# A change to a kernel

A Trainium2 kernel in Tile. Each change is traced through the code before it is run; then its result is given, and at the end why.

## The inputs

From the reference program:

~~~python
D_MODEL = 2048
BATCH = 1
SEQ = 1024
DEPTH = 1
N_MIXERS = 4
MIX_WIDTH = D_MODEL
RMS_EPS = 1e-6
NEG_INF = -1e30
S5_GROUP = 16
S5_GROUPS = MIX_WIDTH // S5_GROUP
S5_STATE = 64
S5_DT_MIN = 1e-3
S5_DT_MAX = 1e-1
DIFF_HEADS = 16
DIFF_HEAD_DIM = MIX_WIDTH // (2 * DIFF_HEADS)
Q_BLOCK = 128
MOBA_HEADS = 16
MOBA_HEAD_DIM = MIX_WIDTH // MOBA_HEADS
MOBA_BLOCK = 256
MOBA_TOPK = 3
MOBA_Q_CHUNK = 16
SWA_Q_HEADS = 32
SWA_KV_HEADS = 4
SWA_HEAD_DIM = MIX_WIDTH // SWA_Q_HEADS
SWA_WINDOW = 128
kernel_name = 'hybrid_s5_diff_moba_swa_trunk'
_drawn_inputs = setup_inputs
def setup_inputs(seed: int = 0) -> dict:
    key = jax.random.key(seed)
    ks = jax.random.split(key, 32)
    f32 = jnp.float32
    d, e = D_MODEL, MIX_WIDTH
    n_a, n_b, n_c, n_d = (_n_layers_of(0), _n_layers_of(1), _n_layers_of(2), _n_layers_of(3))
    g, p, c = S5_GROUPS, S5_STATE, S5_GROUP
    def nrm(k, shape, scale):
        return jax.random.normal(k, shape, f32) * scale
    swa_cols = SWA_Q_HEADS * SWA_HEAD_DIM + 2 * SWA_KV_HEADS * SWA_HEAD_DIM + e
    n_idx = jnp.arange(p, dtype=f32)
    return {
        'x': nrm(ks[0], (BATCH, SEQ, d), 1.0),
        'pre_norm': 1.0 + nrm(ks[1], (DEPTH, d), 0.02),
        'post_norm': 1.0 + nrm(ks[2], (DEPTH, d), 0.02),
        's5_w_in': nrm(ks[3], (n_a, d, 2 * e), d ** -0.5),
        's5_a_re': -0.5 + nrm(ks[4], (n_a, g, p), 0.01),
        's5_a_im': math.pi * n_idx + nrm(ks[5], (n_a, g, p), 0.01),
        's5_log_dt': jax.random.uniform(ks[6], (n_a, g), f32, math.log(S5_DT_MIN), math.log(S5_DT_MAX)),
        's5_b_re': nrm(ks[7], (n_a, g, p, c), (2 * c) ** -0.5),
        's5_b_im': nrm(ks[8], (n_a, g, p, c), (2 * c) ** -0.5),
        's5_c_re': nrm(ks[9], (n_a, g, c, p), 0.5),
        's5_c_im': nrm(ks[10], (n_a, g, c, p), 0.5),
        's5_d': nrm(ks[11], (n_a, e), 1.0),
        's5_w_glu': nrm(ks[12], (n_a, e, e), e ** -0.5),
        's5_b_glu': nrm(ks[13], (n_a, e), 0.01),
        's5_w_out': nrm(ks[14], (n_a, e, d), e ** -0.5),
        'diff_w_in': nrm(ks[15], (n_b, d, 4 * e), d ** -0.5),
        'diff_lq1': nrm(ks[16], (n_b, DIFF_HEAD_DIM), 0.1),
        'diff_lk1': nrm(ks[17], (n_b, DIFF_HEAD_DIM), 0.1),
        'diff_lq2': nrm(ks[18], (n_b, DIFF_HEAD_DIM), 0.1),
        'diff_lk2': nrm(ks[19], (n_b, DIFF_HEAD_DIM), 0.1),
        'diff_subln': 1.0 + nrm(ks[20], (n_b, 2 * DIFF_HEAD_DIM), 0.02),
        'diff_w_out': nrm(ks[21], (n_b, e, d), e ** -0.5),
        'moba_w_in': nrm(ks[22], (n_c, d, 4 * e), d ** -0.5),
        'moba_w_out': nrm(ks[23], (n_c, e, d), e ** -0.5),
        'swa_w_in': nrm(ks[24], (n_d, d, swa_cols), d ** -0.5),
        'swa_sinks': nrm(ks[25], (n_d, SWA_Q_HEADS), 0.5),
        'swa_w_out': nrm(ks[26], (n_d, e, d), e ** -0.5),
    }
def setup_inputs(seed=0):
    import zlib
    import numpy as np
    out = dict(_drawn_inputs(seed))
    spreads = {}
    factors = {'post_norm': 3.904, 's5_a_re': 8.0, 's5_b_glu': 8.0}
    for name, (base, spread) in spreads.items():
        noise = np.random.default_rng([zlib.crc32(name.encode()), seed]).standard_normal(out[name].shape)
        drawn = base * np.exp(spread * noise) if base else spread * noise
        out[name] = jnp.asarray(drawn.astype(out[name].dtype))
    for name, factor in factors.items():
        out[name] = (out[name] * factor).astype(out[name].dtype)
    return out
~~~

## The kernel

This version passes the check below. Parts that the changes do not touch are left out, as marked.

~~~python
import math
from collections import deque
from contextlib import ExitStack
import concourse.bass as bass
import concourse.tile as tile
from concourse import mybir
from concourse._compat import with_exitstack
F32 = mybir.dt.float32
F32R = mybir.dt.float32r
I32 = mybir.dt.int32
AF = mybir.ActivationFunctionType
OP = mybir.AluOpType
AX = mybir.AxisListType
EPS = 1e-6
NS = 8
NK = 128
GC = 16
NP = 64
# ... lines 19 to 45 left out
def _rsqrt(nc, pool, dst, var, tag, n=1, k=1.0, meanwhile=None):
# ... lines 47 to 56 left out
    v.tensor_tensor(dst, r, t, op=OP.mult)
@with_exitstack
def s5_trunk_kernel(ctx: ExitStack, tc: tile.TileContext, x, pre_norm, post_norm, w_in, a_re, a_im,
# ... lines 60 to 63 left out
    KT = D // 128
    G = D // GC
    HB = G // 4
    E2 = 2 * D
    x, out = x[0], out[0]
    w_in, w_glu, w_out = w_in[0], w_glu[0], w_out[0]
    consts = ctx.enter_context(tc.tile_pool(name="consts", bufs=1))
    actp = ctx.enter_context(tc.tile_pool(name="acts", bufs=4 * KT))
    wp = ctx.enter_context(tc.tile_pool(name="weights", bufs=3))
    ev = ctx.enter_context(tc.tile_pool(name="evac", bufs=3))
    ps = ctx.enter_context(tc.tile_pool(name="psum", bufs=4, space=bass.MemoryType.PSUM))
    dram = ctx.enter_context(tc.tile_pool(name="scratch", bufs=1, space=bass.MemoryType.DRAM))
    ctx.enter_context(tc.manual_schedule())
    def bank(tag):
# ... lines 78 to 140 stand in the diff
    cmask = consts.tile([128, GC], F32)
    sgn = consts.tile([128, 1], F32)
    hpi = consts.tile([128, 1], F32)
    nc.gpsimd.iota(kio, pattern=[[1, 128]], base=0, channel_multiplier=-1,
                   allow_small_or_imprecise_dtypes=True)
    v.tensor_scalar(ident, kio, 0.0, None, op0=OP.is_equal)
    nc.gpsimd.iota(kio, pattern=[[1, 128]], base=0, channel_multiplier=0,
                   allow_small_or_imprecise_dtypes=True)
    v.tensor_tensor(cmask, ident[:, 0:16], ident[:, 32:48], op=OP.add)
    v.tensor_tensor(cmask, cmask, ident[:, 64:80], op=OP.add)
    v.tensor_tensor(cmask, cmask, ident[:, 96:112], op=OP.add)
# ... lines 152 to 155 left out
    bhalf = consts.tile([128, KT], F32)
    dcol = consts.tile([128, HB], F32)
    tab2 = consts.tile([128, 3, G // 2], F32)
    tab_d = dram.tile([128, HB, 264], F32, name="tab_d")
# ... lines 160 to 171 stand in the diff
    NQ = KT // 4
    p0 = ExitStack()
    keep = p0.enter_context(tc.tile_pool(name="keep", bufs=1))
    p0s = ExitStack()
    sm = p0s.enter_context(tc.tile_pool(name="small", bufs=1))
    ldt = sm.tile([G, 1], F32, name="ldt")
    lr = sm.tile([G, NP], F32, name="lr")
    li = sm.tile([G, NP], F32, name="li")
    gtmp = sm.tile([2 * KT, 128], F32, name="gtmp")
    dtmp = sm.tile([HB, 4, 32], F32, name="dtmp")
    rstd = sm.tile([128, NS], F32, name="rstd")
    var = sm.tile([128, NS], F32, name="var")
# ... lines 184 to 198 left out
    for t, src in ((ldt, log_dt.rearrange("a g -> g a")), (lr, a_re[0]), (li, a_im[0])):
# ... lines 200 to 203 left out
    for half in range(2):
        for kt in range(KT):
            hT[kt, half] = (actp.tile([128, 512], F32R, name="act"), actp.tile([128, 512], F32R, name="act"))
# ... lines 207 to 213 left out
    sqa = ev.tile([128, 512], F32, name="ev_t", bufs=2)
    sqv = ev.tile([128, 512], F32, name="ev")
    dga = ev.tile([128, 512], F32, name="ev")
# ... lines 217 to 235 left out
    def trans_x(half, kt, bk=None, js=(0, 1, 2, 3)):
        if kt >= KT:
            return
        pb = bank("s") if bk is None else bk
# ... lines 240 to 249 left out
        act.activation(h, pb, AF.Copy, scale=gain[:, kt:kt + 1])
# ... lines 251 to 257 left out
    def small(name):
        return sm.tile([G, NP], F32, name=name)
# ... lines 260 to 349 left out
    for lo_, n in ((1, 1), (2, 2), (4, 4)):
# ... lines 351 to 356 left out
        op(gp.tensor_tensor, pr[:, so], ta[:, :n], tb[:, :n], op=OP.subtract)
# ... lines 358 to 361 left out
    def params(n):
        for _ in range(n):
            if ops:
                ops.popleft()()
    def inv_den():
        v.reciprocal(den, den)
    def vec_gain():
# ... lines 369 to 378 stand in the diff
        v.tensor_copy(dcol, pb[:, :HB])
    x_done = []
    def prep():
        while not x_done:
# ... lines 383 to 386 left out
        big = p1.enter_context(tc.tile_pool(name="prep", bufs=1))
        craw = big.tile([G, GC, 2, NP], F32, name="tabA")
        brw = big.tile([G, 2, NP, GC], F32, name="tabB")
# ... lines 390 to 396 left out
        pb = bank("s")
# ... lines 398 to 404 left out
        for f, p in enumerate((pr, pi)):
            po = pst[:, :, f].rearrange("p h g t -> p t h g")
            for t0 in range(0, 9, 4):
                nt = min(4, 9 - t0)
                pb = bank("s")
# ... lines 410 to 416 left out
        def transposed(src, st, scale):
            o = st.rearrange("p h g c -> p c h g")
            for c0 in range(0, GC, 4):
                pb = bank("s")
# ... lines 421 to 425 left out
        for _ in range(YA):
            yield
        st = big.tile([128, HB, 2, 4, GC], F32, name="st12")
# ... lines 429 to 438 left out
        for c0 in (0, 8):
            sl = slice(c0, c0 + 8)
            for o, a, b, op in ((0, 0, 1, OP.subtract), (1, 1, 0, OP.add)):
                t1 = ev.tile([128, 512], F32, name="ev_t", bufs=2).rearrange("g (c p) -> g c p", c=8)[:G]
                t2 = ev.tile([128, 512], F32, name="ev").rearrange("g (c p) -> g c p", c=8)[:G]
# ... lines 444 to 449 left out
        st = big.tile([128, HB, 4, GC], F32, name="st3")
        for _ in range(YB):
            yield
        for _ in transposed(lambda c: bb[:, c].rearrange("g a p -> g (a p)"), st, 1.0):
            yield
        nc.gpsimd.dma_start(tab_d[:, :, 128:192], st.rearrange("p h g c -> p h (g c)"))
        zpad = ev.tile([128, 128], F32, name="ev_t", bufs=2)
# ... lines 457 to 463 left out
    s5 = None
    S_b = []
    def s5_begin():
        nonlocal s5
        s5 = s5s.enter_context(tc.tile_pool(name="s5", bufs=1))
# ... lines 469 to 474 stand in the diff
        st = {}
        blk, o = divmod(h, 2)
        def tab():
            st["t"] = s5.tile([128, 264], F32, name="tab", bufs=2)
            nc.sync.dma_start(st["t"], tab_d[:, h])
        def tab_in():
            n = G * 2 * NP
            st["P"] = s5.tile([128, 4, 2, NP], F32, name="pw")
            st["B"] = s5.tile([128, 4, 2, NP], F32, name="bb")
            a = pw_d[0, 4 * h]
            nc.sync.dma_start(st["P"].rearrange("p g f n -> p (g f n)"),
                              bass.AP(tensor=a.tensor, offset=a.offset, ap=[[n, 8], [0, GC], [1, 512]]))
            a = bb_d[0, 4 * h]
            nc.sync.dma_start(st["B"].rearrange("p g f n -> p (g f n)"),
                              bass.AP(tensor=a.tensor, offset=a.offset, ap=[[0, 8], [n, GC], [1, 512]]))
        def out_coef(part):
            t = st["t"]
            def cf(i):
                return t[:, 192 + 36 * i:228 + 36 * i].rearrange("p (g t) -> p g t", g=4)[:, :, :, None] \
                    .to_broadcast([128, 4, 9, GC])
            def fld(f):
                return t[:, 64 * f:64 * f + 64].rearrange("p (g c) -> p g c", g=4)[:, :, None, :] \
                    .to_broadcast([128, 4, 9, GC])
            if part == 0:
# ... lines 499 to 505 stand in the diff
        def in_coef(part):
            P, B = st["P"], st["B"]
            shp = [128, 4, 2, NP]
            if part == 0:
                st["wa"] = s5.tile(shp, F32, name="rotcb")
                v.tensor_tensor(st["wa"], P[:, :, 0:1].to_broadcast(shp), B, op=OP.mult)
            elif part == 1:
                st["wb"] = s5.tile(shp, F32, name="rotsb")
                v.tensor_tensor(st["wb"], P[:, :, 1:2].to_broadcast(shp), B, op=OP.mult)
            else:
                W = st["W1"] = s5.tile([128, 4, 2, NP], F32, name="W1", bufs=2)
# ... lines 517 to 543 left out
        def build():
            pb = st["Hp"] = bank("s")
# ... lines 546 to 560 left out
        def load_u():
            st["U"] = s5.tile([128, 4, NK], F32, name="U", bufs=2)
            nc.sync.dma_start(st["U"], u_d[blk].rearrange("s c g k -> (s c) g k")[:, 4 * o:4 * o + 4])
        def chunk_in():
            pb = bank("s")
            pv = st["pv"] = pb.rearrange("p (h i k) -> p h i k", h=2, i=2)
# ... lines 567 to 570 left out
                                  lhsT=st["W1"][:, 2 * i + par, hh],
                                  rhs=st["U"][:, 2 * i + par], start=True, stop=True, tile_position=(0, 64 * par))
        def times(src, which):
# ... lines 574 to 580 stand in the diff
            X = st["X"] = s5.tile(rot, F32, name="rotX")
            for i in range(2):
                r8 = tab2[:, 0, 2 * h + i:2 * h + i + 1].to_broadcast([128, NK])
                for hh in range(2):
                    v.tensor_tensor_scan(X[:, hh, i], r8, st["V"][:, hh, i], 0.0, op0=OP.mult, op1=OP.add)
        def state(par):
            S = S_b[0].rearrange("p (i a) k -> p a i k", a=2)
            n = NK - 1
            sl = slice(64 * par, 64 * par + 64)
            A, B = st["A"], st["B"]
            v.tensor_tensor(S[0:64, par, :, 1:], A[sl, 0, :, :n], B[sl, 1, :, :n], op=OP.subtract)
            v.tensor_tensor(S[64:128, par, :, 1:], A[sl, 1, :, :n], B[sl, 0, :, :n], op=OP.add)
        def output():
            pb = st["y"] = bank("s")
# ... lines 595 to 599 left out
        def gelu(i):
            y = st["y"]
            if i == 0:
                t = st["gt"] = s5.tile([128, 512], F32, name="gel_t")
                act.activation(t, y, AF.Square)
                act.activation(t, t, AF.Copy, scale=C0 * 0.044715, bias=C0)
            elif i == 1:
                v.tensor_tensor(st["gt"], st["gt"], y, op=OP.mult)
# ... lines 608 to 617 stand in the diff
                (22, build, ()), (26, evac, ()), (34, load_u, ()), (44, chunk_in, ()),
# ... lines 619 to 625 stand in the diff
    def plan(start):
        at(start, s5_begin)
# ... lines 628 to 633 stand in the diff
        for _ in range(n):
            if bg[0] is not None and slot[0] >= BG0:
                if next(bg[0], 0) == 0:
                    bg[0] = None
                    plan(slot[0] + 14)
            for f, a in thunks.pop(slot[0], []):
                f(*a)
            slot[0] += 1
    def flush():
        while bg[0] is not None or thunks:
# ... lines 644 to 647 left out
    def begin_piece():
        i = PI[0]
        PI[0] += 1
# ... lines 651 to 685 stand in the diff
        else:
            o = ev.tile([128, 512], F32, name="ev")
            v.scalar_tensor_tensor(o, evw[h], 1.0, p, op0=OP.add, op1=OP.mult)
            (nc.sync if t < 2 * KT - 2 else nc.gpsimd).dma_start(z_d[t - KT][h], o)
# ... lines 690 to 696 left out
    NE = min(7, KT)
    pp0 = {0: bank("d")}
    first = [trans_x(0, k, None if k < 4 else bank("d"), (0, 1)) for k in range(NE)]
    for s in (2, 3):
# ... lines 701 to 704 left out
        if s == 3:
            split_piece(0)
# ... lines 707 to 713 stand in the diff
    for i in range(4 * NQ):
        hook(0, i * KT // (4 * NQ), sq_x, 4 + i // NQ, i % NQ)
# ... lines 716 to 725 left out
    for ui, (t, halves) in enumerate(units):
        pp = {h: bank("d") for h in halves} if ui else pp0
        lastz = ui == len(units) - 1
        for k0 in range(0, KT, 4):
            i = PI[0]
            wh, wl = begin_piece()
            for s in xload.get(i, ()):
                load_x(s)
            for j in range(4):
                kt = k0 + j
                js = slice(j * 128, (j + 1) * 128)
                tg = [(pp[h], hT[kt, h][0], hT[kt, h][1]) for h in halves]
# ... lines 738 to 741 left out
                for o, xh, xl in tg:
                    pe.matmul(o, lhsT=wl[:, js], rhs=xh, start=False, stop=kt == KT - 1)
# ... lines 744 to 747 left out
                for f, a in hooks.get((ui, kt), ()):
                    f(*a)
                if ui == 2 and kt == KT - 1:
                    x_done.append(1)
                advance(len(halves))
# ... lines 753 to 760 stand in the diff
        if KT < 16 or lastz:
            while pending:
                evac_unit(*pending.popleft()[1])
        if ui == len(units) - 2:
# ... lines 765 to 782 stand in the diff
        queue = back if queue is None else queue
        got = {}
        def item(i):
            if i < n:
                got[i] = load(i)
            if i >= lag:
# ... lines 789 to 936 stand in the diff
    def out_scale(h):
        yv = fin.tile([128, 4], F32, name="yv")
# ... lines 939 to 947 stand in the diff
    def out_store(h, s, n, q):
# ... lines 949 to 1011 stand in the diff
            while front:
                front.popleft()()
        while any(g[0] == 0 and g[1] == s for g in gained):
            gain_next()
        yv = fin.tile([128, 1], F32, name="yp", bufs=2)
        y1 = fin.tile([128, 1], F32, name="yq", bufs=2)
# ... lines 1018 to 1020 left out
        Ys = Y[0, s, 1]
        v.tensor_tensor(Ys, pp[s], Ys, op=OP.add)
        j = ev.tile([128, 512], F32, name="ev_t", bufs=2)
# ... lines 1024 to 1034 left out
def kernel(**inputs):
# ... lines 1036 to 1040 left out
    for name in _INS:
        a = np.ascontiguousarray(inputs[name])
        arrays[f"in_{name}_dram"] = a
        args.append(nc.dram_tensor(f"in_{name}_dram", a.shape, mybir.dt.from_np(a.dtype), kind="ExternalInput").ap())
    shape = tuple(inputs['x'].shape)
    args.append(nc.dram_tensor("out_0_dram", shape, F32, kind="ExternalOutput").ap())
# ... lines 1047 to 1050 left out
~~~

## The check

Each version is built for the chip and then run in the instruction-level simulator with its race detector on. The run must end, and the outputs must be finite and agree with the reference within bounds. A version can fail by a data race, a semaphore race, a deadlock, NaN or inf, wrong values, a read of memory that it has not written, or a refusal by the build. The simulator fills memory that was never written with NaN and refuses most reads of bytes that still belong to an earlier tile. Tile gives a tile its slot at its first write; tiles of one tag take their slots in the order in which the code first writes them, while other ready work may be reordered; a deadlock over slots is found when the kernel is built. The race detector takes semaphore waits and drains, with what follows from them, as order. Queue order serves between TensorE's matmuls and transposes, except in the row-tile case below; on another engine it does not order a compute instruction's write after an earlier compute instruction's read, whatever the distance. It also counts as data races, when nothing orders them, two engines on one PSUM bank and 32-partition quadrant, reads included; two matmuls from different row tiles of one tiling mode into one bank and quadrant; and two Pool instructions in which different Q7 cores both read or both write the same 16 partitions, the cores being counted from each operand's start partition. A wait on an engine's compute instruction covers its earlier compute instructions. Most reads of SBUF or PSUM bytes last written under another tensor's name are refused, padding included.

## Change 1, to the kernel above

~~~diff
--- before.py
+++ after.py
@@ -78,63 +78,65 @@
         return ps.tile([128, 512], F32, tag=tag, name="ps_" + tag)
     assert KT == 16
     KH = KT // 2
-    TERMS = {1: ((0, 0), (1, 1), OP.add), 2: ((0, 0),), 3: ((0, 1), (1, 1), OP.subtract),
-             4: ((1, 0), (0, 0), OP.subtract), 5: ((1, 1),), 6: ((0, 0), (0, 1), OP.add),
-             7: ((1, 0), (1, 1), OP.add)}
-    PRODUCTS = (3, 6, 1, 2, 4, 5, 7)
+    WTERM = {1: (1, 1), 2: (2, 1), 3: (2, 2), 4: "T4", 5: "T1", 6: "T2", 7: "T3"}
+    ATERM = {1: "A11", 2: "A12", 3: "S4", 4: "A22", 5: "S1", 6: "S2", 7: "S3"}
+    GLU_ORDER = (1, 6, 7, 4, 5, 3, 2)
+    OUT_ORDER = (5, 1, 6, 7, 4, 3, 2)
     pieces = []
     units = [(0, (0,)), (1, (0,)), (0, (1,)), (1, (1,))] + [(t, (0, 1)) for t in range(2, 2 * KT)]
     for t, _ in units:
         for k0 in range(0, KT, 4):
             pieces.append(("in", t, k0))
-    for n in range(KT // 2):
-        for k0 in range(0, KT, 2):
-            pieces.append(("glu", n, k0))
-    for m in PRODUCTS:
-        for nb in range(2):
-            for kt in range(KH):
-                pieces.append(("out", m, (nb, kt)))
+    for kind, order in (("glu", GLU_ORDER), ("out", OUT_ORDER)):
+        for m in order:
+            for nb in range(2):
+                for kt in range(KH):
+                    pieces.append((kind, m, (nb, kt)))
     last = len(pieces) - KH
     raw_t, hi_t, lo_t = {}, {}, {}
-    def rows_cg(w, kt, c0, cols=512):
-        n = w.shape[1]
-        return bass.AP(tensor=w.tensor, offset=w.offset + kt * 128 * n + c0,
-                       ap=[[n, GC], [GC * n, 8], [1, cols]])
-    def quad(kt, nb, kh, nh):
-        return rows_cg(w_out, KH * kh + kt, 1024 * nh + 512 * nb)
+    late = {}
+    def quad(kind, q, kt, c0, cols=512):
+        r, c = q
+        r0 = (1024 * (r - 1) if kind == "glu" else 1024 * (2 - r)) + 128 * kt
+        c0 += 1024 * (c - 1)
+        return (w_glu if kind == "glu" else w_out)[r0:r0 + 128, c0:c0 + cols]
     def load_piece(i, ahead=False):
         if i >= len(pieces) or i >= last and not ahead:
             return
         kind, a, b = pieces[i]
-        if kind == "out":
-            nb, kt = b
-            r = raw_t[i] = wp.tile([128, 512], F32, name="w_raw", bufs=4)
-            nc.sync.dma_start(r, t_d[a][nb][kt] if a in t_d else quad(kt, nb, *TERMS[a][0]))
-            return
-        r = raw_t[i] = wp.tile([128, 512], F32, name="w_raw", bufs=4)
+        r = raw_t[i] = [wp.tile([128, 512], F32R, name="w_raw", bufs=7)]
+        rf = r[0].bitcast(F32)
         if kind == "in":
             src = w_in[b * 128:(b + 4) * 128, a * 128:(a + 1) * 128].rearrange("(k p) n -> p k n", p=128)
-            nc.sync.dma_start(r.rearrange("p (k n) -> p k n", k=4), src)
+            nc.sync.dma_start(rf.rearrange("p (k n) -> p k n", k=4), src)
+            return
+        nb, kt = b
+        t = WTERM[a]
+        if isinstance(t, tuple):
+            nc.sync.dma_start(rf, quad(kind, t, kt, 512 * nb))
+        elif (kind, t) in t_d:
+            nc.sync.dma_start(rf, t_d[kind, t][kt][:, 512 * nb:512 * nb + 512])
         else:
-            for k in range(2):
-                nc.sync.dma_start(r[:, 256 * k:256 * k + 256], rows_cg(w_glu, b + k, a * 256, 256))
+            nc.sync.dma_start(rf, quad(kind, {"T3": (2, 2), "T4": (2, 1)}[t], kt, 512 * nb))
+            o = late["act2"].tile([128, 512], F32, name="act2")
+            nc.sync.dma_start(o, quad(kind, (1, 2), kt, 512 * nb) if t == "T3" else
+                              t_d[kind, "T2"][kt][:, 512 * nb:512 * nb + 512])
+            r.append(o)
     def split_piece(i):
         if i >= len(pieces) or i not in raw_t:
             return
-        r = raw_t.pop(i)
-        kind = pieces[i][0]
+        l, *more = raw_t.pop(i)
+        lf = l.bitcast(F32)
+        if more:
+            v.tensor_tensor(more[0], lf, more[0], op=OP.subtract)
+            lf = more[0]
+        h = (wp if i < last else actp).tile([128, 512], F32R, name="w_hi" if i < last else "act")
+        act.activation(h, lf, AF.Copy)
         if i >= last:
-            h, l = actp.tile([128, 512], F32R, name="act"), actp.tile([128, 512], F32R, name="act")
-        else:
-            h, l = wp.tile([128, 512], F32R, name="w_hi"), wp.tile([128, 512], F32R, name="w_lo")
-        if kind == "out":
-            rv, hv, lv = r, h, l
-        else:
-            rv = r.rearrange("p (j g c) -> p j c g", j=4, c=GC)
-            hv = h.rearrange("p (j c g) -> p j c g", j=4, c=GC)
-            lv = l.rearrange("p (j c g) -> p j c g", j=4, c=GC)
-        act.activation(hv, rv, AF.Copy)
-        v.tensor_tensor(lv, rv, hv.bitcast(F32), op=OP.subtract)
+            l = actp.tile([128, 512], F32R, name="act")
+        elif pieces[i][0] == "in" or (pieces[i][0], WTERM[pieces[i][1]]) not in t_d:
+            l = wp.tile([128, 512], F32R, name="w_raw", bufs=7)
+        v.tensor_tensor(l, lf, h.bitcast(F32), op=OP.subtract)
         hi_t[i], lo_t[i] = h, l
     ident = consts.tile([128, 128], F32)
     kio = consts.tile([128, 128], F32)
@@ -160,12 +162,12 @@
     pw_d = dram.tile([8, G, 2, NP], F32, name="pw_d")
     bb_d = dram.tile([GC, G, 2, NP], F32, name="bb_d")
     u_d = [dram.tile([NS, GC, 8, NK], F32, name=f"u_d{t}") for t in range(KT)]
-    g_d = [dram.tile([NS, GC, 8, NK], F32, name=f"g_d{t}") for t in range(KT)]
+    g_d = [dram.tile([8, GC, NS, NK], F32, name=f"g_d{t}") for t in range(KT)]
     z_d = [dram.tile([2, 128, 512], F32, name=f"z_d{t}") for t in range(KT)]
-    y_d = [[dram.tile([128, 512], F32, name=f"y_d{h}_{k}") for k in range(KH)] for h in range(2)]
-    s_d = {m: [dram.tile([128, 512], F32, name=f"s_d{m}_{k}") for k in range(KH)] for m in (1, 2, 4, 5, 6, 7)}
-    t_d = {m: [[dram.tile([128, 512], F32, name=f"t_d{m}_{nb}_{kt}") for kt in range(KH)] for nb in range(2)]
-           for m in (1, 3, 4, 6, 7)}
+    t_d = {(kind, t): [dram.tile([128, 1024], F32, name=f"{kind}_{t}_{kt}") for kt in range(KH)]
+           for kind, ts in (("glu", ("T1", "T2", "T3", "T4")), ("out", ("T1", "T2"))) for t in ts}
+    gs_d = {t: [dram.tile([128, 512], F32, name=f"g_{t}_{kt}") for kt in range(KH)] for t in ("S1", "S2")}
+    ys_d = {t: [dram.tile([128, 512], F32, name=f"y_{t}_{kt}") for kt in range(KH)] for t in ATERM.values()}
     NHP = 3
     hp_d = [dram.tile([128, 2, 128], F32, name=f"hp_d{i}") for i in range(NHP)]
     xk = x.rearrange("(k s) d -> s k d", s=NS)
@@ -369,10 +371,9 @@
         pb = bank("s")
         pe.transpose(pb[:, :2 * KT], gtmp, ident[:2 * KT, :2 * KT])
         v.tensor_copy(gain, pb[:, :KT])
-    bperm = sm.tile([2 * KT, 128], F32, name="bperm")
     def vec_rest():
         pb = bank("s")
-        pe.transpose(pb[:, :2 * KT], bperm, ident[:2 * KT, :2 * KT])
+        pe.transpose(pb[:, :2 * KT], gtmp, ident[:2 * KT, :2 * KT])
         v.tensor_scalar(bhalf, pb[:, KT:2 * KT], 0.5, None, op0=OP.mult)
         pb = bank("s")
         pe.transpose(pb[:, :HB], dtmp.rearrange("h j c -> h (j c)"), ident[:HB, :HB])
@@ -469,6 +470,8 @@
         t = s5.tile([128, 4, NK], F32, name="S")
         v.memset(t, 0.0)
         S_b.append(t)
+    def s5_tile():
+        return s5.tile([128, 256], F32, name="wsum", bufs=4)
     C0 = math.sqrt(2.0 / math.pi)
     rot = [128, 2, 2, NK]
     def s5_steps(h):
@@ -499,7 +502,7 @@
                 st["Q"] = s5.tile([128, 4, 9, GC], F32, name="Q", bufs=2)
                 v.tensor_tensor(st["Q"], cf(0), fld(0), op=OP.mult)
             elif part == 1:
-                st["tmp"] = s5.tile([128, 4, 9, GC], F32, name="otmp")
+                st["tmp"] = s5.tile([128, 4, 9, GC], F32, name="otmp", tag="rotV")
                 v.tensor_tensor(st["tmp"], cf(1), fld(1), op=OP.mult)
             else:
                 v.tensor_tensor(st["Q"], st["Q"], st["tmp"], op=OP.add)
@@ -574,7 +577,7 @@
             st["A" if which == "cb" else "B"] = s5.tile(rot, F32, name="rot" + which)
             v.tensor_tensor(st["A" if which == "cb" else "B"], st[src], st[which], op=OP.mult)
         def unrot():
-            V = st["V"] = s5.tile(rot, F32, name="rotV")
+            V = st["V"] = s5.tile(rot, F32, name="rotV", tag="rotV")
             v.tensor_tensor(V[:, 0], st["A"][:, 0], st["B"][:, 1], op=OP.add)
             v.tensor_tensor(V[:, 1], st["A"][:, 1], st["B"][:, 0], op=OP.subtract)
         def scan():
@@ -608,10 +611,10 @@
             elif i == 2:
                 act.activation(st["gt"], st["gt"], AF.Tanh)
             else:
-                g = s5.tile([128, 512], F32, name="gel_g", bufs=2)
+                g = s5.tile([128, 512], F32, name="gel_g")
                 v.scalar_tensor_tensor(g, st["gt"], 1.0, y, op0=OP.add, op1=OP.mult)
-                nc.gpsimd.dma_start(g_d[blk].rearrange("s c g k -> (s c) g k")[:, 4 * o:4 * o + 4],
-                                    g.rearrange("p (g k) -> p g k", g=4))
+                for j in range(4):
+                    nc.gpsimd.dma_start(g_d[blk][4 * o + j].rearrange("c s k -> s c k"), g[:, NK * j:NK * j + NK])
         return [(0, tab, ()), (1, tab_in, ()), (8, in_coef, (0,)), (9, in_coef, (1,)), (10, in_coef, (2,)),
                 (12, phase, (0,)), (13, phase, (1,)), (14, phase, (2,)),
                 (15, out_coef, (0,)), (16, out_coef, (1,)), (17, out_coef, (2,)), (18, sincos, ()),
@@ -619,7 +622,29 @@
                 (48, times, ("pv", "cb")), (49, times, ("pv", "sb")), (50, unrot, ()), (51, scan, ()),
                 (52, times, ("X", "cb")), (53, times, ("X", "sb")), (54, state, (0,)), (55, state, (1,)),
                 (62, output, ()), (65, gelu, (0,)), (67, gelu, (1,)), (68, gelu, (2,)), (70, gelu, (3,))]
-    TICK = 26
+    def weight_sums(kind, kt, c, tile_):
+        b = {}
+        cols = slice(256 * c, 256 * c + 256)
+        qs = ((1, 1), (1, 2), (2, 2)) + (((2, 1),) if kind == "glu" else ())
+        def load():
+            for q in qs:
+                b[q] = tile_()
+                nc.sync.dma_start(b[q], quad(kind, q, kt, 256 * c, 256))
+        def sub(t, x, y, into):
+            v.tensor_tensor(b[into], b[x], b[y], op=OP.subtract)
+            nc.gpsimd.dma_start(t_d[kind, t][kt][:, cols], b[into])
+        def first():
+            sub("T1", (1, 2), (1, 1), (1, 1))
+            if kind == "glu":
+                sub("T3", (2, 2), (1, 2), (1, 2))
+        def second():
+            sub("T2", (2, 2), (1, 1), (2, 2))
+            if kind == "glu":
+                sub("T4", (2, 1), (2, 2), (2, 1))
+        return load, first, second
+    tsets = deque(lambda f, kind=kind, kt=kt, c=c: weight_sums(kind, kt, c, f)
+                  for kind in ("glu", "out") for c in range(4) for kt in range(KH))
+    TICK, TSET = 26, 17
     thunks = {}
     def at(slot, f, *a):
         thunks.setdefault(slot, []).append((f, a))
@@ -628,6 +653,13 @@
         for h in range(HB):
             for off, f, a in s5_steps(h):
                 at(start + TICK * h + off, f, *a)
+        i = start + 20
+        while tsets and i + 10 < start + TICK * HB + 60:
+            load, first, second = tsets.popleft()(s5_tile)
+            at(i, load)
+            at(i + 7, first)
+            at(i + 8, second)
+            i += TSET
     slot = [0]
     bg = [prep()]
     def advance(n):
@@ -651,35 +683,31 @@
         load_piece(i + LA)
         split_piece(i + SA)
         return hi_t.pop(i), lo_t.pop(i)
-    gact = {}
-    to_fetch = deque((kt, half) for kt in range(KT) for half in range(2))
-    fetched = deque()
-    def fetch_g():
-        if to_fetch:
-            kt, half = to_fetch.popleft()
-            r = act2.tile([128, 512], F32, name="act2")
-            nc.sync.dma_start(r.rearrange("p (s k) -> p s k", s=4),
-                              g_d[kt].rearrange("s c g k -> (c g) s k")[:, 4 * half:4 * half + 4])
-            fetched.append((kt, half, r))
-    def split(r, pool=None, name="act"):
-        pool = pool or actp
-        h, l = pool.tile([128, 512], F32R, name=name), pool.tile([128, 512], F32R, name=name)
+    def g_src(q, kt):
+        h, kh = q
+        return g_d[KH * (kh - 1) + kt].rearrange("g c s k -> (g c) (s k)")[:, 512 * (h - 1):512 * h]
+    S = {}
+    def pair(pool):
+        name = "act2" if pool is not actp else "act"
+        return pool.tile([128, 512], F32R, name=name), pool.tile([128, 512], F32R, name=name)
+    def split(h, l, r=None):
+        r = l.bitcast(F32) if r is None else r
         act.activation(h, r, AF.Copy)
         v.tensor_tensor(l, r, h.bitcast(F32), op=OP.subtract)
-        return h, l
-    def next_g():
-        if fetched:
-            kt, half, r = fetched.popleft()
-            gact[kt, half] = split(r)
-            fetch_g()
+    first_of_g = deque()
+    def first_g():
+        if first_of_g:
+            kt, h, l = first_of_g.popleft()
+            split(h, l)
+            S["glu", 1][kt] = h, l
     pending = deque()
     evw = {}
     def evac_unit(t, h, p, i):
         if t < KT:
             o = ev.tile([128, 4, NK], F32, name="ev")
             act.activation(o[:, ::-1], p.rearrange("p (s k) -> p s k", s=4), AF.Copy)
-            dst = u_d[t].rearrange("s c g k -> (c g) s k")[:, 4 * (1 - h):4 * (1 - h) + 4]
-            nc.sync.dma_start(dst, o)
+            for j in range(4):
+                nc.sync.dma_start(u_d[t][4 * (1 - h) + j].rearrange("c g k -> g c k"), o[:, j])
         elif i == 0:
             w = evw[h] = ev.tile([128, 512], F32, name="ev_t", bufs=2)
             act.activation(w, p, AF.Tanh, scale=0.5)
@@ -707,7 +735,6 @@
         for k in range(NE):
             trans_x(0, k, first[k], (s,))
     split_piece(1)
-    v.tensor_copy(bperm.rearrange("k (c g) -> k c g", c=GC), gtmp.rearrange("k (g c) -> k c g", c=GC))
     hooks = {}
     def hook(ui, kt, f, *a):
         hooks.setdefault((ui, kt), []).append((f, a))
@@ -753,8 +780,8 @@
                 for _ in range(len(halves)):
                     if pending and pending[0][0] <= slot[0]:
                         evac_unit(*pending.popleft()[1])
-                if lastz:
-                    next_g()
+                if lastz and kt % 2 == 1:
+                    first_g()
         for i in range(1 if t < KT else 2):
             for h in pp:
                 pending.append((slot[0] + 4 + 2 * i, (t, h, pp[h], i)))
@@ -765,18 +792,19 @@
             flush()
             s5s.close()
             fin = ctx.enter_context(tc.tile_pool(name="fin", bufs=1))
-            act2 = ctx.enter_context(tc.tile_pool(name="act2", bufs=KT))
-            for _ in range(KT):
-                fetch_g()
+            act2 = late["act2"] = ctx.enter_context(tc.tile_pool(name="act2", bufs=KT))
+            S["glu", 1] = {}
+            for kt in range(KH):
+                h, l = pair(act2)
+                nc.sync.dma_start(l.bitcast(F32), g_src((1, 1), kt))
+                first_of_g.append((kt, h, l))
     ok = out.rearrange("(k s) d -> s k d", s=NS)
-    front, back = deque(), deque()
-    groups = [0]
-    side = deque()
+    front, mid, back, side = deque(), deque(), deque(), deque()
     def step():
-        for _ in range(2 if len(front) > 4 else 1):
+        for _ in range(2):
             if front:
                 front.popleft()()
-        for q in (back, side):
+        for q in (back, mid, mid, side):
             if q:
                 q.popleft()()
     def ahead(n, load, use, lag=2, queue=None):
@@ -789,148 +817,146 @@
                 use(i - lag, got.pop(i - lag))
         for i in range(n + lag):
             queue.append(lambda i=i: item(i))
-    def banks():
-        groups[0] += 1
-        return [bank("ds"[groups[0] % 2]) for _ in range(4)]
     def store(dst, t):
         nc.gpsimd.dma_start(dst, t)
-    def fetch(src):
-        r = ev.tile([128, 512], F32, name="ev")
-        nc.sync.dma_start(r, src)
-        return r
-    S = {}
-    def get_sum(m, kt):
-        pool, name = (act2, "act2") if m in (3, 2, 7) else (actp, "act")
-        h, l = pool.tile([128, 512], F32R, name=name), pool.tile([128, 512], F32R, name=name)
-        nc.sync.dma_start(l.bitcast(F32), y_d[0][kt] if m == 3 else s_d[m][kt])
-        return h, l
-    def use_sum(m, kt, hl):
-        h, l = hl
-        act.activation(h, l.bitcast(F32), AF.Copy)
-        v.tensor_tensor(l, l.bitcast(F32), h.bitcast(F32), op=OP.subtract)
-        S[m][kt] = hl
-    def fetch_sums(m):
-        S[m] = {}
-        ahead(KH, lambda kt: get_sum(m, kt), lambda kt, hl: use_sum(m, kt, hl))
-    def weight_sums(i):
-        kt, nb = i % KH, i // KH
-        b = {}
+    def fetch(src, pool):
+        t = pool.tile([128, 512], F32, name="act" if pool is actp else "act2")
+        nc.sync.dma_start(t, src)
+        return t
+    def fetch_a(kind, m):
+        term = ATERM[m]
+        S[kind, m] = {}
+        quads = {"A11": (1, 1), "A12": (1, 2), "A21": (2, 1), "A22": (2, 2)}
+        def get(kt):
+            h, l = pair(actp)
+            raw = []
+            if kind == "out":
+                nc.sync.dma_start(l.bitcast(F32), ys_d[term][kt])
+            elif term == "S2":
+                raw = [fetch(g_src(q, kt), actp) for q in ((2, 1), (2, 2), (1, 1))]
+            elif term == "S3":
+                raw = [fetch(g_src(q, kt), actp) for q in ((1, 1), (2, 1))]
+            elif term == "S4":
+                raw = [fetch(g_src((1, 2), kt), act2), fetch(gs_d["S2"][kt], act2)]
+            else:
+                nc.sync.dma_start(l.bitcast(F32), gs_d["S1"][kt] if term == "S1" else g_src(quads[term], kt))
+            return h, l, raw
+        def use(kt, t):
+            h, l, raw = t
+            if len(raw) == 3:
+                a, b, c = raw
+                v.tensor_tensor(b, a, b, op=OP.add)
+                store(gs_d["S1"][kt], b)
+                v.tensor_tensor(c, b, c, op=OP.subtract)
+                store(gs_d["S2"][kt], c)
+                raw = [c]
+            elif raw:
+                a, b = raw
+                v.tensor_tensor(a, a, b, op=OP.subtract)
+                raw = [a]
+            split(h, l, *raw)
+            S[kind, m][kt] = h, l
+        ahead(KH, get, use)
+    X, U2, U3, K1, K2 = {}, {}, {}, {}, {}
+    def add_to(d, k, p, a):
+        o = a[k] if d is a else actp.tile([128, 512], F32, name="act")
+        v.tensor_tensor(o, p, a[k], op=OP.add)
+        d[k] = o
+    def first_product(k, p):
+        X[k] = actp.tile([128, 512], F32, name="act")
+        act.activation(X[k], p, AF.Copy)
+    def gate_tile(h, n, q):
+        st = {}
+        k = n % KH
         def load():
-            for q in ((0, 0), (1, 1), (0, 1), (1, 0)):
-                b[q] = act2.tile([128, 512], F32, name="act2")
-                nc.sync.dma_start(b[q], quad(kt, nb, *q))
-        def add(m, into):
-            p, q, op = TERMS[m]
-            t = act2.tile([128, 512], F32, name="act2") if into is None else b[into]
-            v.tensor_tensor(t, b[p], b[q], op=op)
-            store(t_d[m][nb][kt], t)
-        return load, *(lambda m=m, q=q: add(m, q)
-                       for m, q in ((1, None), (3, None), (7, (1, 1)), (4, (1, 0)), (6, (0, 1))))
-    def glu_evac(m, pp):
-        k = m % KH
-        st = {}
-        def gate(h):
-            z = fin.tile([128, 512], F32, name="zl", bufs=2)
-            nc.sync.dma_start(z, z_d[m][h])
-            q = st[h] = ev.tile([128, 512], F32, name="ev_t", bufs=2)
-            act.activation(q, pp[h], AF.Tanh, scale=0.25, bias=bhalf[:, m:m + 1])
-            st["z"] = z
-        def mix(h):
-            q, z = st[h], st["z"]
-            f = fin.tile([128, 512], F32, name="gf")
-            gh, gl = gact[m, h]
-            v.tensor_tensor(f, gh.bitcast(F32), gl.bitcast(F32), op=OP.add)
-            v.scalar_tensor_tensor(q, q, 1.0, z, op0=OP.add, op1=OP.mult)
-            v.tensor_tensor(q, q, f, op=OP.mult)
-        def first():
-            store(y_d[0][k], st[0])
-            store(y_d[1][k], st[1])
-            v.tensor_tensor(st[0], st[1], st[0], op=OP.subtract)
-        def first_out():
-            store(s_d[6][k], st[0])
-        def recall():
-            st["r"] = [fetch(y_d[h][k]) for h in range(2)]
-        def second():
-            store(s_d[4][k], st[1])
-            r0, r1 = st["r"]
-            t = st["t"] = ev.tile([128, 512], F32, name="ev")
-            v.tensor_tensor(t, r0, st[1], op=OP.add)
-            v.tensor_tensor(r0, r0, st[0], op=OP.add)
-            v.tensor_tensor(r1, r1, st[1], op=OP.add)
-            v.tensor_tensor(st[0], st[0], st[1], op=OP.subtract)
-        def second_out():
-            store(s_d[1][k], st["t"])
-            store(s_d[5][k], st["r"][0])
-            store(s_d[2][k], st["r"][1])
-            store(s_d[7][k], st[0])
-        steps = [lambda: gate(0), lambda: mix(0), lambda: gate(1), lambda: mix(1)]
-        return steps + ([first, first_out] if m < KH else [recall, second, second_out])
-    side.extend([lambda: None] * 12)
-    plans = [weight_sums(i) for i in range(2 * KH)]
-    side.append(plans[0][0])
-    for i, p in enumerate(plans):
-        side.append(plans[i + 1][0] if i + 1 < 2 * KH else lambda: None)
-        side.extend(p[1:])
-    for n in range(KT // 2):
-        pp = banks()
-        for k0 in range(0, KT, 2):
-            if n == KT // 2 - 1 and k0 == 4:
-                fetch_sums(3)
-            wh, wl = begin_piece()
-            for i in range(2):
-                kt = k0 + i
-                for j in range(2):
-                    js = slice((2 * i + j) * 128, (2 * i + j + 1) * 128)
-                    tg = [(pp[2 * j + half], *gact[kt, half]) for half in range(2)]
-                    for o, gh, gl in tg:
-                        pe.matmul(o, lhsT=wh[:, js], rhs=gh, start=kt == 0, stop=False)
-                    for o, gh, gl in tg:
-                        pe.matmul(o, lhsT=wh[:, js], rhs=gl, start=False, stop=False)
-                    for o, gh, gl in tg:
-                        pe.matmul(o, lhsT=wl[:, js], rhs=gh, start=False, stop=kt == KT - 1)
-                for _ in range(2):
-                    next_g()
-                step()
-        for j in range(2):
-            front.extend(glu_evac(2 * n + j, pp[2 * j:2 * j + 2]))
+            st["z"] = fin.tile([128, 512], F32, name="zl", bufs=2)
+            nc.sync.dma_start(st["z"], z_d[n][h - 1])
+            st["g"] = fin.tile([128, 512], F32, name="gl", bufs=2)
+            nc.sync.dma_start(st["g"], g_src((h, 1 + n // KH), k))
+        def tanh():
+            act.activation(q[k], q[k], AF.Tanh, scale=0.25, bias=bhalf[:, n:n + 1])
+        def mix():
+            t = q[k]
+            v.scalar_tensor_tensor(t, t, 1.0, st["z"], op0=OP.add, op1=OP.mult)
+            v.tensor_tensor(t, t, st["g"], op=OP.mult)
+        def sums():
+            if (h, n // KH) == (2, 0):
+                store(ys_d["A22"][k], K1[k])
+            elif (h, n // KH) == (2, 1):
+                v.tensor_tensor(K1[k], U3[k], K1[k], op=OP.add)
+                store(ys_d["S1"][k], K1[k])
+                K2[k] = U3.pop(k)
+            elif (h, n // KH) == (1, 1):
+                t = U2.pop(k)
+                store(ys_d["A11"][k], t)
+                v.tensor_tensor(K1[k], K1[k], t, op=OP.subtract)
+                store(ys_d["S2"][k], K1[k])
+                r = K2.pop(k)
+                v.tensor_tensor(r, t, r, op=OP.subtract)
+                store(ys_d["S3"][k], r)
+            else:
+                t, r = X.pop(k), K1.pop(k)
+                store(ys_d["A12"][k], t)
+                v.tensor_tensor(r, t, r, op=OP.subtract)
+                store(ys_d["S4"][k], r)
+        return load, tanh, mix, sums
+    def gate_tiles(h, ns, q):
+        tiles = [gate_tile(h, n, q) for n in ns]
+        mid.append(tiles[0][0])
+        for i, t in enumerate(tiles):
+            if i + 1 < len(tiles):
+                mid.append(tiles[i + 1][0])
+            mid.extend(t[1:])
+    def glu_evac(m, nb, pp):
+        ks = range(4 * nb, 4 * nb + 4)
+        for k, p in zip(ks, pp):
+            if m == 1:
+                front.append(lambda k=k, p=p: first_product(k, p))
+                continue
+            for d, a in {6: ((U2, X),), 7: ((U3, U2),), 4: ((K1, U3),), 5: ((U3, U3), (U2, U2)), 3: ((U2, U2),),
+                         2: ((X, X),)}[m]:
+                front.append(lambda k=k, p=p, d=d, a=a: add_to(d, k, p, a))
+        if m in (4, 5, 3, 2):
+            h, nh, q = {4: (2, 0, K1), 5: (2, 1, U3), 3: (1, 1, U2), 2: (1, 0, X)}[m]
+            gate_tiles(h, [KH * nh + k for k in ks], q)
+    kinds = [("glu", m) for m in GLU_ORDER] + [("out", m) for m in OUT_ORDER]
     Y = {}
     ysum = [fin.tile([128, 4, 4], F32, name=f"ysum{h}") for h in range(2)]
     yr = [fin.tile([128, 4], F32, name=f"yr{h}") for h in range(2)]
     pgain = []
+    gained = deque()
     def y_tile(h, s, n):
-        if (h, s, n) not in Y:
-            Y[h, s, n] = actp.tile([128, 512], F32, name="act")
+        Y[h, s, n] = actp.tile([128, 512], F32, name="act")
         return Y[h, s, n]
     def final(h, s, n):
         j = ev.tile([128, 512], F32, name="ev_t", bufs=2)
         act.activation(j, Y[h, s, n], AF.Square, accum_out=ysum[h][:, s, n:n + 1])
         gained.append((h, s, n))
-    gained = deque()
     def gain_next():
-        if gained and pgain:
+        if gained:
             h, s, n = gained.popleft()
             v.tensor_tensor(Y[h, s, n], Y[h, s, n], pgain[n], op=OP.mult)
+    def late_sums(s, lo, hi):
+        v.tensor_tensor(Y[0, s, hi], Y[0, s, hi], Y[1, s, hi], op=OP.add)
+        v.tensor_tensor(Y[1, s, hi], Y[1, s, lo], Y[1, s, hi], op=OP.add)
+        final(1, s, hi)
     def out_evac(m, nb, s, p):
         lo, hi = nb, 2 + nb
-        if m == 3:
-            act.activation(y_tile(0, s, hi), p, AF.Copy)
-        elif m == 6:
-            v.tensor_tensor(y_tile(1, s, hi), p, Y[0, s, hi], op=OP.add)
+        if m == 5:
+            act.activation(y_tile(1, s, hi), p, AF.Copy)
         elif m == 1:
             act.activation(y_tile(0, s, lo), p, AF.Copy)
-            v.tensor_tensor(Y[1, s, hi], p, Y[1, s, hi], op=OP.add)
-        elif m == 5:
-            v.tensor_tensor(Y[0, s, lo], Y[0, s, lo], p, op=OP.subtract)
+        elif m == 6:
+            v.tensor_tensor(y_tile(0, s, hi), p, Y[0, s, lo], op=OP.add)
+        elif m == 7:
+            v.tensor_tensor(y_tile(1, s, lo), p, Y[0, s, hi], op=OP.add)
+            mid.append(lambda: late_sums(s, lo, hi))
+        elif m == 4:
+            v.tensor_tensor(Y[1, s, lo], p, Y[1, s, lo], op=OP.add)
+            final(1, s, lo)
+        elif m == 3:
             v.tensor_tensor(Y[0, s, hi], p, Y[0, s, hi], op=OP.add)
             final(0, s, hi)
-        elif m == 2:
-            act.activation(y_tile(1, s, lo), p, AF.Copy)
-            v.tensor_tensor(Y[1, s, hi], Y[1, s, hi], p, op=OP.subtract)
-            final(1, s, hi)
-        elif m == 4:
-            v.tensor_tensor(Y[0, s, lo], p, Y[0, s, lo], op=OP.add)
-            v.tensor_tensor(Y[1, s, lo], p, Y[1, s, lo], op=OP.add)
-            final(1, s, lo)
         else:
             v.tensor_tensor(Y[0, s, lo], p, Y[0, s, lo], op=OP.add)
             final(0, s, lo)
@@ -939,9 +965,9 @@
         v.tensor_reduce(yv, ysum[h], axis=AX.X, op=OP.add)
         v.tensor_scalar(yv, yv, 1.0 / (64.0 * D), EPS, op0=OP.mult, op1=OP.add)
         _rsqrt(nc, fin, yr[h], yv, "yr", 4, 0.125)
-    def out_x(h, s, n, pool):
-        xr = ev.tile([128, 512], F32, name="ev") if pool is ev else pool.tile([128, 512], F32, name="act")
-        nc.sync.dma_start(xr, xk[4 * h + s][:, n * 512:(n + 1) * 512])
+    def out_x(h, s, n):
+        xr = act2.tile([128, 512], F32, name="act2")
+        nc.gpsimd.dma_start(xr, xk[4 * h + s][:, n * 512:(n + 1) * 512])
         return xr
     def out_add(h, s, n, xr):
         v.scalar_tensor_tensor(Y[h, s, n], Y[h, s, n], yr[h][:, s:s + 1], xr, op0=OP.mult, op1=OP.add)
@@ -949,63 +975,77 @@
         q.dma_start(ok[4 * h + s][:, n * 512:(n + 1) * 512], Y[h, s, n])
     def load_gain():
         for n in range(4):
-            g = fin.tile([128, 512], F32, name=f"pgain{n}")
+            g = act2.tile([128, 512], F32, name="act2")
             nc.gpsimd.dma_start(g, bass.AP(tensor=post_norm.tensor, offset=post_norm.offset + 512 * n,
                                            ap=[[0, 128], [1, 512]]))
             pgain.append(g)
     def second_half(i, xr):
-        s, n = i // 4, i % 4
+        s, n = divmod(i, 4)
         while any(g[0] == 1 and g[1] == s for g in gained):
             gain_next()
         out_add(1, s, n, xr)
         if i > 0:
-            out_store(1, (i - 1) // 4, (i - 1) % 4, nc.gpsimd)
+            out_store(1, *divmod(i - 1, 4), nc.gpsimd)
     xs = {}
-    for q, m in enumerate(PRODUCTS):
-        if q + 1 < len(PRODUCTS):
-            nm = PRODUCTS[q + 1]
-            fetch_sums(nm)
-        if m == 2:
+    side.extend([lambda: None] * 20)
+    while tsets:
+        side.extend(tsets.popleft()(lambda: act2.tile([128, 512], F32, name="act2")[:, :256]))
+        side.extend([lambda: None] * 2)
+    for q, (kind, m) in enumerate(kinds):
+        if q + 1 < len(kinds):
+            fetch_a(*kinds[q + 1])
+        if (kind, m) == ("out", 5):
             load_gain()
-        if m == 5:
-            side.extend([lambda: None] * 5)
+        if (kind, m) == ("out", 3):
+            side.extend([lambda: None] * 6)
             side.append(lambda: out_scale(1))
-            ahead(16, lambda i: out_x(1, i // 4, i % 4, ev), second_half, queue=side)
+            ahead(16, lambda i: out_x(1, *divmod(i, 4)), second_half, lag=4, queue=side)
             side.append(lambda: out_store(1, 3, 3, nc.gpsimd))
         for nb in range(2):
-            pp = banks()
-            if m == 7 and nb == 1:
+            pp = [bank("ds"[nb]) for _ in range(4)]
+            if (kind, m, nb) == ("out", 2, 1):
                 break
             for kt in range(KH):
                 wh, wl = begin_piece()
-                yh, yl = S[m][kt]
-                if m == 7:
+                ah, al = S[kind, m][kt]
+                start, stop = kt == 0, kt == KH - 1
+                if (kind, m) == ("out", 2):
                     load_piece(last + kt, True)
                     split_piece(last + kt - 2)
+                for j in range(4):
+                    js = slice(j * 128, (j + 1) * 128)
+                    if kind == "glu":
+                        terms = ((wh[:, js], ah), (wh[:, js], al), (wl[:, js], ah))
+                    else:
+                        terms = ((ah[:, js], wh), (ah[:, js], wl), (al[:, js], wh))
+                    for i, (st_, mv) in enumerate(terms):
+                        pe.matmul(pp[j], lhsT=st_, rhs=mv, start=start and i == 0, stop=stop and i == 2)
+                step()
+                if kind == "out":
+                    gain_next()
+                if (kind, m) == ("out", 2):
+                    for j in range(12 * kt // KH, 12 * (kt + 1) // KH):
+                        xs[divmod(j, 4)] = out_x(0, *divmod(j, 4))
+            if kind == "glu":
+                glu_evac(m, nb, pp)
+            else:
                 for s in range(4):
-                    ss = slice(s * 128, (s + 1) * 128)
-                    pe.matmul(pp[s], lhsT=yh[:, ss], rhs=wh, start=kt == 0, stop=False)
-                    pe.matmul(pp[s], lhsT=yh[:, ss], rhs=wl, start=False, stop=False)
-                    pe.matmul(pp[s], lhsT=yl[:, ss], rhs=wh, start=False, stop=kt == KH - 1)
-                step()
-                gain_next()
-                if m == 7:
-                    for j in (2 * kt, 2 * kt + 1):
-                        xs[divmod(j, 4)] = out_x(0, *divmod(j, 4), actp)
-            for s in range(4):
-                front.append(lambda m=m, nb=nb, s=s, p=pp[s]: out_evac(m, nb, s, p))
+                    front.append(lambda m=m, nb=nb, s=s, p=pp[s]: out_evac(m, nb, s, p))
     ws = []
     for s in range(4):
         ss = slice(s * 128, (s + 1) * 128)
+        if s == 1:
+            for n in range(4):
+                xs[3, n] = out_x(0, 3, n)
         for kt in range(KH):
             if s == 0:
                 split_piece(last + kt + min(2, KH - 1 - kt))
                 ws.append((hi_t.pop(last + kt), lo_t.pop(last + kt)))
             wh, wl = ws[kt]
-            yh, yl = S[7][kt]
-            pe.matmul(pp[s], lhsT=yh[:, ss], rhs=wh, start=kt == 0, stop=False)
-            pe.matmul(pp[s], lhsT=yh[:, ss], rhs=wl, start=False, stop=False)
-            pe.matmul(pp[s], lhsT=yl[:, ss], rhs=wh, start=False, stop=kt == KH - 1)
+            ah, al = S["out", 2][kt]
+            pe.matmul(pp[s], lhsT=ah[:, ss], rhs=wh, start=kt == 0, stop=False)
+            pe.matmul(pp[s], lhsT=ah[:, ss], rhs=wl, start=False, stop=False)
+            pe.matmul(pp[s], lhsT=al[:, ss], rhs=wh, start=False, stop=kt == KH - 1)
             step()
             gain_next()
         if s == 0:
~~~

### Trace

1. Hunks in order.
- Tables and piece list: the glu weights become seven products like the output weights. `w_raw` goes 4 to 7 slots, `w_lo` disappears, and some pieces take an `act2` tile.
- DRAM tiles: `g_d` becomes [8, GC, NS, NK]; `t_d` is keyed by (kind, term); `gs_d`, `ys_d` are new; `y_d`, `s_d` go.
- `bperm` goes; `vec_rest` transposes `gtmp`.
- s5 pool: `wsum` x4, `otmp` on tag `rotV`, `gel_g` 2 to 1 slot, four stores of g.
- `weight_sums` every 17 slots; leftovers go on `side`.
- `split`, `first_g`, four u stores.
- `fetch_a`, gates, sums, `out_evac`; `out_x` moves to `act2` on gpsimd; the main loop and the tail change.

2. Channel order. Formerly `hv`/`rv` permuted columns to (c g), and `bperm`, `rows_cg` followed. Now all is natural. The u store sends `o[:, j]`, partition 16g+c, to `u_d[t][..].rearrange("c g k -> g c k")`, shape [8,16,128] against [128,128]. The loader still reads (s c) g k, so the layout agrees. Equal counts with unequal ranks already occur in `tab_in` (8,16,512 into 128 by 512). The g store sends partition (s c) to `"c s k -> s c k"` of group 4o+j, and `g_src` reads (g c)(s k). Bias, z and w_glu rows are natural too. This closes.

3. Weight algebra. `first` gives T1 = B12-B11 in b[(1,1)], then T3 = B22-B12. `second` gives B22 minus b[(1,1)], which is now T1, so T2 is right; T4 is B21-T2, the negative of the usual form, and product 4 is therefore added. For the output, T3 is (2,2)-(1,2) and T4 is (2,1)-T2, made in `split_piece`. Consistent.

4. Activation algebra. S2's raws are A21, A22, A11: b = S1, c = S1-A11. S3 = A11-A21, S4 = A12-S2. Products: U2 = P1+P6, U3 = U2+P7, K1 = U3+P4 (C21), U3+P5 (C22), U2+P5+P3 (C12), X+P2 (C11). The gate map (2,0),(2,1),(1,1),(1,0) matches. For the output `quad` uses rows `1024 * (2 - r)`, so column halves swap: nh 0 is column 2. `ys_d["A22"]` from (2,0), S1 = U3+K1, S2 = K1-A11, S3 = A11-K2, S4 = A12-K1 all follow.

5. Are the sums written before they are fetched? `mid` gets 16 items per nb and pops two per step, 8 steps per nb, so it drains exactly. Glu 5's second gates finish in glu 3's first half; (out,5) S1 is fetched in glu 2. A11, S2, S3 finish in glu 2's first half; fetches begin at out 5. S4 finishes in out 5's first half; its fetch begins at out 4. In front, glu 5 has 8 items at two per step; tile 0 is done at step 1 while its tanh is popped at step 2. Closed.

6. Are all weight sums there? HB = 32: the window is 20 to below 882 past start, step 17, so 51 of 64 sets. The 32 glu sets come first. The 13 left are out, c = 2 from kt 3, and c = 3. `side`: 20 + 13*5 = 85 steps against 112 glu steps; (out,5) loads start only a few pieces before step 112. Written in time.

7. `wsum`: four tiles loaded at i, last use i+8, next load i+17, four slots. `rotV`: otmp of head h+1 lives at 42-43 of head h, V at 50-51, the next otmp at 68. No overlap. Pool bytes: rotV and otmp together lose 2048, gel_g 2048, wsum adds 4096: level. Weights stay at 10 tiles.

8. `actp`, 64 slots. hT fills it until the last unit's matmuls, all emitted before `fetch_a`. Glu 1: 16 + 9 raws + 8. Glu 6: 32 + 6 + 16 = 54. Glu 7: 56. Glu 5: S5 16, S4 16, X, U2, U3, K1 32: 64. Glu 3 and glu 2: at most 64. Out 4 and out 3: 32 + Y 32 = 64. Out 2: S 16, Y 32, last weights 16: 64. It is full but never over, since the older pair's matmuls are emitted first.

9. `act2`, 16 slots. The first pairs take all 16 and die at step 16; side sets start at step 21. Late: `pgain` 4, plus `out_x(1)` up to 5, plus 12 of half 0. At kt 7 of out 2 live tiles are `pgain` 0 and 1, x13..x15 and 11 of half 0 = 16, and the twelfth half-0 load is asked for. Does it close a cycle? Its slot comes from `second_half(13)` on VectorE at the first step of the tail; x13 is already loaded, and that add does not wait on the twelfth load. VectorE's work before that add uses none of the blocked tiles, so gpsimd only stalls. At `s == 1` four more loads take slots freed by then, and one of them needs a slot of xs[0,*]; the tail lines that use xs[0,*] are partly left out, but they stand in the s loop before it.

10. `w_raw`, FIFO of raws and los. LA and SA are left out; the old 4 raws and 3 los suggest about 5 and 2. Then a steady trip holds LA+2 = 7. In out 2, kt 2: raws i+4..i+7, last, last+1 and lo i+3 fill seven; lo(i+4) waits for matmul i+3, whose operands exist. After that split the raw frees. No cycle at those values.

11. In-place lo: `l` stays the raw tile where the term is in `t_d`. h is an activation of lf, then `l = lf - h` writes the F32R view elementwise over itself, legal and rounded on write. T3/T4 pieces of out take a fresh `l`, since their term is not in `t_d`; lf is then the `act2` tile.

12. PSUM: nb 0 uses tag d, nb 1 tag s, four banks each. Fronts evacuate within 4 of the 8 steps before reuse, and Tile orders bank users. Each group has one start (kt 0, i 0), which is the Trainium skill's PSUM page's condition for accumulation, and its own bank, so no other group's start falls in it while it is open.

13. Output: Y1hi = P5, Y0lo = P1, Y0hi = P6+P1, Y1lo = P7+U2. `late_sums` adds P5 to both, in `mid`, by about step 3 of out 4, before product 4's first evacuation at the next half. Gains follow `final` through `gained`; `pgain` is loaded at out 5. `out_scale(1)` comes at step 7 of out 3, after the last half-1 finals. Correct.

14. Forecast: no certain fault is met. The riskiest access is the `act2` load oversubscribed in out 2; `second_half`'s `out_add`, which frees x13 without needing it, closes it. What remains open is the hidden LA/SA and tail. It should pass.

Verdict before the run: it passes the check (chance of passing: 77 in 100).

### Result

The version passed the check. It also gave the right result on a Trainium2 chip.

## Why change 1 passed

A near version was refused by the build:

~~~text
ValueError: Not enough space for pool "s5" with 51.3125 kb per partition, max_allocated=0 in MemoryType.SB. There was 49.71875 kb per partition left
  Pool allocated at kernel.py:467
  line 1090, in kernel: s5_trunk_kernel(tc, *args)
~~~

From that version to this one (the hunks that bear on the fault; 9 others are left out):

~~~diff
--- before.py
+++ after.py
@@ -105,8 +105,5 @@
             return
         kind, a, b = pieces[i]
-        if i < last:
-            r = raw_t[i] = [wp.tile([128, 512], F32R, name="w_raw", bufs=6)]
-        else:
-            r = raw_t[i] = [actp.tile([128, 512], F32R, name="act")]
+        r = raw_t[i] = [wp.tile([128, 512], F32R, name="w_raw", bufs=7)]
         rf = r[0].bitcast(F32)
         if kind == "in":
@@ -132,7 +129,12 @@
         lf = l.bitcast(F32)
         if more:
-            v.tensor_tensor(lf, lf, more[0], op=OP.subtract)
+            v.tensor_tensor(more[0], lf, more[0], op=OP.subtract)
+            lf = more[0]
         h = (wp if i < last else actp).tile([128, 512], F32R, name="w_hi" if i < last else "act")
         act.activation(h, lf, AF.Copy)
+        if i >= last:
+            l = actp.tile([128, 512], F32R, name="act")
+        elif pieces[i][0] == "in" or (pieces[i][0], WTERM[pieces[i][1]]) not in t_d:
+            l = wp.tile([128, 512], F32R, name="w_raw", bufs=7)
         v.tensor_tensor(l, lf, h.bitcast(F32), op=OP.subtract)
         hi_t[i], lo_t[i] = h, l
@@ -501,5 +503,5 @@
                 v.tensor_tensor(st["Q"], cf(0), fld(0), op=OP.mult)
             elif part == 1:
-                st["tmp"] = s5.tile([128, 4, 9, GC], F32, name="otmp")
+                st["tmp"] = s5.tile([128, 4, 9, GC], F32, name="otmp", tag="rotV")
                 v.tensor_tensor(st["tmp"], cf(1), fld(1), op=OP.mult)
             else:
@@ -576,5 +578,5 @@
             v.tensor_tensor(st["A" if which == "cb" else "B"], st[src], st[which], op=OP.mult)
         def unrot():
-            V = st["V"] = s5.tile(rot, F32, name="rotV")
+            V = st["V"] = s5.tile(rot, F32, name="rotV", tag="rotV")
             v.tensor_tensor(V[:, 0], st["A"][:, 0], st["B"][:, 1], op=OP.add)
             v.tensor_tensor(V[:, 1], st["A"][:, 1], st["B"][:, 0], op=OP.subtract)
@@ -610,5 +612,5 @@
                 act.activation(st["gt"], st["gt"], AF.Tanh)
             else:
-                g = s5.tile([128, 512], F32, name="gel_g", bufs=2)
+                g = s5.tile([128, 512], F32, name="gel_g")
                 v.scalar_tensor_tensor(g, st["gt"], 1.0, y, op0=OP.add, op1=OP.mult)
                 for j in range(4):
~~~

The tightest place is the SBUF left for pool "s5". The message gives the near version's demand as 51.3125 kb per partition against 49.71875 kb left, short by 1.59375 kb.

Two edits in that pool close it. `name="otmp", tag="rotV"` puts otmp (4\*9\*16\*4 = 2304 bytes) and V (2\*2\*128\*4 = 2048 bytes) on one slot of 2304, saving 2048 bytes. `name="gel_g"` without `bufs=2` saves 2048 more. Demand falls to 47.3125 kb.

The same edit takes `w_raw` from `bufs=6` to `bufs=7`, which costs 2 kb outside the pool and leaves 47.71875 kb. By this count the pool fits with 0.40625 kb, 416 bytes, to spare. The rule comes from the message: a pool must fit in what is left per partition.

Sharing the slot is safe by the slots printed. With `TICK` 26, the next head's otmp is written at 42 and last read at 43, V is written at 50 and read at 51, and the following otmp comes at 68.

Against the old passing kernel the total is level: s5 loses 2048 twice and `wsum` adds 4\*1024, while weights go from 4+3+3 tiles to 7+3. Each saving alone, with 2 kb less demand, would miss by 1.59375 kb (not run).

The trace in hindsight. Step 7 decided it: it found the s5 total level, weights still at 10 tiles, and the rotV lifetimes disjoint. The near version's message confirms that this was the tight place.

Step 10 is false in "raws i+4..i+7, last, last+1 and lo i+3 fill seven". At kt 2 of out 2 the piece is i = last-6, so i+6 is last and i+7 is last+1: two tiles are counted twice, and the list holds five. Its steady count also rested on guessed values of LA and SA, which are left out; step 9 left part of the tail unseen. The pass settles that no slot cycle, race or wrong value arises there at the real values. The chip result is right as well.

To carry over. When a change adds buffers to one SBUF pool or deepens another, add up every pool live at once per partition, and check that tiles put on one tag with a single slot have disjoint write-to-last-read spans.
